# Splitting the kept-row loads and the output stores into two row ranges each, with new totals for their semaphores

A Trainium2 kernel in raw Bass, reviewed for correctness before it was run.

## The reference

~~~python
import jax, jax.numpy as jnp
from jax import lax
import numpy as np
D_MODEL = 1024
BATCH = 1
SEQ = 1024
DEPTH = 1
MIX_WIDTH = D_MODEL
POOL_WIDTH = MIX_WIDTH // 2
SGU_WIDTH = MIX_WIDTH - POOL_WIDTH
POOL_WINDOWS = (2, 4, 8, 16)
POOL_GROUPS = len(POOL_WINDOWS)
POOL_GROUP_DIM = POOL_WIDTH // POOL_GROUPS
SGU_CHUNK = 128
SGU_HEADS = 4
SGU_HEAD_DIM = SGU_WIDTH // SGU_HEADS
IN_PROJ_WIDTH = POOL_WIDTH + 2 * SGU_WIDTH
PEER_HEADS = 8
PEER_N_KEYS = 128
PEER_N_EXPERTS = PEER_N_KEYS * PEER_N_KEYS
PEER_D_KEY = 256
PEER_HALF = PEER_D_KEY // 2
PEER_TOPK = 16
PEER_TOKEN_BLOCK = 128
N_MOD = 6
EPS = 1e-6
kernel_name = "hybrid_pool_sgu_peer_adaln"
def rms_norm(x, g):
    xf = x.astype(jnp.float32)
    y = xf * lax.rsqrt(jnp.mean(xf * xf, axis=-1, keepdims=True) + EPS)
    return (y * g.astype(jnp.float32)).astype(x.dtype)
def layer_norm(x, g, b):
    xf = x.astype(jnp.float32)
    mu = jnp.mean(xf, axis=-1, keepdims=True)
    xc = xf - mu
    y = xc * lax.rsqrt(jnp.mean(xc * xc, axis=-1, keepdims=True) + EPS)
    return (y * g.astype(jnp.float32) + b.astype(jnp.float32)).astype(x.dtype)
def modulate(h, shift, scale):
    return h * (1 + scale) + shift
def pool_mixer(a, w_pool, pool_scale):
    B, S, _ = a.shape
    af = a.astype(jnp.float32).reshape(B, S, POOL_GROUPS, POOL_GROUP_DIM)
    cs = jnp.cumsum(af, axis=1)
    pos = jnp.arange(1, S + 1, dtype=jnp.float32)
    outs = []
    for g, w in enumerate(POOL_WINDOWS):
        c_g = cs[:, :, g]
        prev = jnp.pad(c_g, ((0, 0), (w, 0), (0, 0)))[:, :S]
        mean = (c_g - prev) / jnp.minimum(pos, float(w))[None, :, None]
        outs.append(mean - af[:, :, g])
    pooled = jnp.stack(outs, axis=2)
    y = jnp.einsum('bsgc,gcd->bsgd', pooled, w_pool.astype(jnp.float32))
    y = y.reshape(B, S, POOL_WIDTH) * pool_scale.astype(jnp.float32)
    return y.astype(a.dtype)
def spatial_gating(u, v, ln_g, ln_b, w_spatial, b_spatial):
    B, S, _ = u.shape
    n = S // SGU_CHUNK
    vn = layer_norm(v, ln_g, ln_b).astype(jnp.float32)
    vn = vn.reshape(B, n, SGU_CHUNK, SGU_HEADS, SGU_HEAD_DIM)
    mask = jnp.tril(jnp.ones((SGU_CHUNK, SGU_CHUNK), dtype=bool))
    w = jnp.where(mask[None], w_spatial.astype(jnp.float32), 0.0)
    mixed = jnp.einsum('hts,bnshc->bnthc', w, vn)
    mixed = mixed + b_spatial.astype(jnp.float32).T[None, None, :, :, None]
    uf = u.astype(jnp.float32).reshape(B, n, SGU_CHUNK, SGU_HEADS, SGU_HEAD_DIM)
    return (uf * mixed).reshape(B, S, SGU_WIDTH).astype(u.dtype)
def peer_ffn(h, w_query, sub_keys, expert_down, expert_up):
    B, S, D = h.shape
    tokens = h.reshape(-1, PEER_TOKEN_BLOCK, D)
    def block(xb):
        T = xb.shape[0]
        q = (xb @ w_query).astype(jnp.float32).reshape(T, PEER_HEADS, 2, PEER_HALF)
        scores = jnp.einsum('thpd,hpkd->thpk', q, sub_keys.astype(jnp.float32))
        s_top, i_top = lax.top_k(scores, PEER_TOPK)
        cand = s_top[:, :, 0, :, None] + s_top[:, :, 1, None, :]
        cand_idx = i_top[:, :, 0, :, None] * PEER_N_KEYS + i_top[:, :, 1, None, :]
        cand = cand.reshape(T, PEER_HEADS, PEER_TOPK * PEER_TOPK)
        cand_idx = cand_idx.reshape(T, PEER_HEADS, PEER_TOPK * PEER_TOPK)
        best, sel = lax.top_k(cand, PEER_TOPK)
        idx = jnp.take_along_axis(cand_idx, sel, axis=-1)
        gate = jax.nn.softmax(best, axis=-1)
        u_e = expert_down[idx]
        v_e = expert_up[idx]
        act = jax.nn.gelu(jnp.einsum('thkd,td->thk', u_e, xb).astype(jnp.float32), approximate=False)
        return jnp.einsum('thk,thkd->td', (gate * act).astype(xb.dtype), v_e)
    return lax.map(block, tokens).reshape(B, S, D)
def setup_inputs(seed: int = 0) -> dict:
    key = jax.random.key(seed)
    ks = jax.random.split(key, 20)
    f = jnp.float32
    D = D_MODEL
    L = DEPTH
    nrm = lambda k, shape, s: jax.random.normal(k, shape, f) * s
    return {
        "x": nrm(ks[0], (BATCH, SEQ, D), 1.0),
        "c": nrm(ks[1], (BATCH, D), 1.0),
        "w_ada": nrm(ks[2], (L, D, N_MOD * D), 0.5 * D ** -0.5),
        "b_ada": nrm(ks[3], (L, N_MOD * D), 0.02),
        "g_norm1": 1.0 + nrm(ks[4], (L, D), 0.05),
        "w_in": nrm(ks[5], (L, D, IN_PROJ_WIDTH), D ** -0.5),
        "w_pool": nrm(ks[6], (L, POOL_GROUPS, POOL_GROUP_DIM, POOL_GROUP_DIM), POOL_GROUP_DIM ** -0.5),
        "pool_scale": 1.0 + nrm(ks[7], (L, POOL_WIDTH), 0.1),
        "sgu_ln_g": 1.0 + nrm(ks[8], (L, SGU_WIDTH), 0.05),
        "sgu_ln_b": nrm(ks[9], (L, SGU_WIDTH), 0.02),
        "w_spatial": nrm(ks[10], (L, SGU_HEADS, SGU_CHUNK, SGU_CHUNK), SGU_CHUNK ** -0.5),
        "b_spatial": 1.0 + nrm(ks[11], (L, SGU_HEADS, SGU_CHUNK), 0.05),
        "w_out": nrm(ks[12], (L, MIX_WIDTH, D), MIX_WIDTH ** -0.5),
        "g_norm2": 1.0 + nrm(ks[13], (L, D), 0.05),
        "w_query": nrm(ks[14], (L, D, PEER_HEADS * PEER_D_KEY), D ** -0.5),
        "sub_keys": nrm(ks[15], (L, PEER_HEADS, 2, PEER_N_KEYS, PEER_HALF), PEER_HALF ** -0.5),
        "expert_down": nrm(ks[16], (L, PEER_N_EXPERTS, D), D ** -0.5),
        "expert_up": nrm(ks[17], (L, PEER_N_EXPERTS, D), PEER_HEADS ** -0.5),
        "g_final": 1.0 + nrm(ks[18], (D,), 0.05),
    }
def reference(x, c, w_ada, b_ada, g_norm1, w_in, w_pool, pool_scale, sgu_ln_g, sgu_ln_b, w_spatial, b_spatial, w_out, g_norm2, w_query, sub_keys, expert_down, expert_up, g_final):
    c_act = jax.nn.silu(c)
    for l in range(DEPTH):
        mod = jnp.einsum('bd,de->be', c_act, w_ada[l]) + b_ada[l]
        shift1, scale1, gate1, shift2, scale2, gate2 = jnp.split(mod[:, None, :], N_MOD, axis=-1)
        h = modulate(rms_norm(x, g_norm1[l]), shift1, scale1)
        proj = h @ w_in[l]
        a = proj[..., :POOL_WIDTH]
        u = proj[..., POOL_WIDTH:POOL_WIDTH + SGU_WIDTH]
        v = proj[..., POOL_WIDTH + SGU_WIDTH:]
        mixed = jnp.concatenate([
            pool_mixer(a, w_pool[l], pool_scale[l]),
            spatial_gating(u, v, sgu_ln_g[l], sgu_ln_b[l], w_spatial[l], b_spatial[l]),
        ], axis=-1)
        x = x + gate1 * (mixed @ w_out[l])
        h = modulate(rms_norm(x, g_norm2[l]), shift2, scale2)
        x = x + gate2 * peer_ffn(h, w_query[l], sub_keys[l], expert_down[l], expert_up[l])
    return rms_norm(x, g_final)
_drawn_inputs = setup_inputs
def setup_inputs(seed=0):
    import zlib
    import numpy as np
    out = dict(_drawn_inputs(seed))
    spreads = {}
    factors = {'g_norm1': 2.98,
     'pool_scale': 2.839,
     'sgu_ln_g': 6.421,
     'sgu_ln_b': 27.971,
     'b_spatial': 4.462,
     'g_norm2': 14.271}
    for name, (base, spread) in spreads.items():
        noise = np.random.default_rng([zlib.crc32(name.encode()), seed]).standard_normal(out[name].shape)
        drawn = base * np.exp(spread * noise) if base else spread * noise
        out[name] = __import__('jax').numpy.asarray(drawn.astype(out[name].dtype))
    for name, factor in factors.items():
        out[name] = (out[name] * factor).astype(out[name].dtype)
    return out
~~~

## The kernel before

This version passed the check below.

Parts that the change does not touch are left out, as marked.

~~~python
from contextlib import ExitStack
import numpy as np
import concourse.bass as bass
from concourse import mybir
F32 = mybir.dt.float32
U32 = mybir.dt.uint32
ALU = mybir.AluOpType
ACT = mybir.ActivationFunctionType
AX_X = mybir.AxisListType.X
P = 128
D = 1024
SEQ = 1024
TILES = SEQ // P
KC = D // P
HALF = 512
QUADS = 4
QROWS = P // QUADS
QCOLS = D // QUADS
POOL_WINDOWS = (2, 4, 8, 16)
GROUPS = len(POOL_WINDOWS)
HALO = max(POOL_WINDOWS)
IN_WIDTH = 3 * HALF
N_MOD = 6
SHIFT1, SCALE1, GATE1, SHIFT2, SCALE2, GATE2 = range(N_MOD)
HEADS = 8
SIDES = 2 * HEADS
KEYS = 128
TOPK = 16
SLOTS = HEADS * TOPK
EPS = 1e-6
LOWEST = -3.0e38
PAIR = 2
PAIRS = HEADS // PAIR
TURNS = TILES * PAIRS
TURN = PAIR * TOPK
GATHERS = TURN // QUADS
SIDE = KC * P + KEYS
RING_MIX = 7
RING = 9
RING_WORK = 6
MIX_TILES = 2
LATE_SLOT = 268
LATE_ORDER = (4, 5, 7, 8, 6, 0, 1, 2, 3)
ADA_STAGE = (0, 1, 0, 1, 0, 0)
ADA_FILL = (1, 1, 2, 2, 3, 4)
ROOT1, FACTOR1, SCALE_H, TURN_H, COPY_H = 0, 1, 2, 3, 4
PROJECT_V, NORM_V, ROOT_V, SCALE_V = 5, 9, 10, 12
PROJECT_A, PROJECT_U, SPATIAL, COPY_A, COPY_U = 9, 13, 14, 13, 21
WINDOWS, MEANS, GATED, POOLED, COPY_Y, PROJECT_OUT, RESIDUAL = 21, 22, 23, 24, 25, 25, 34
MIX_STEPS = RESIDUAL + 1
MIX_HEAD = PROJECT_A
MIX_AT = {1: -MIX_HEAD, 2: 31, 3: 70, 4: 109, 5: 150, 6: 190, 7: 230}
SCALE_W_SLOTS = (3, 6, 9, 12)
STATS2, ROOT2, NORM2, TURN_H2, COPY_H2 = 0, 1, 2, 3, 4
PREP_AT = [45, 36, 28] + [24] * (TILES - 3)
SCALE_SLOT, ADD_SLOT, SQUARE_SLOT, PAIR_SUM_SLOT, ROOT_SLOT, NORM_SLOT = 0, 3, 5, 7, 9, 11
END_LATER = [0, 10] + [0] * (TILES - 2)
SPLIT_SLOT = SLOTS * TILES - PAIR * PAIR * GATHERS
SPLIT_SCALE, SPLIT_ADD, SPLIT_SQUARE, SPLIT_PAIR, SPLIT_ROOT, SPLIT_NORM = 1, 3, 5, 7, 9, 11
ENDS = [(t, 0, QUADS) for t in range(TILES - 1)] + [(TILES - 1, 0, 2), (TILES - 1, 2, QUADS)]
KEPT_FROM = 3
TO_END_SLOT = 80
ROWS_STEP, SUM_STEP, GATE_STEP, SPREAD_STEP = 14, 15, 17, 18
ROUTE_STEPS = 19
EXP_SLOT, MOVE_SLOT = 11, 19
SIDES_BEFORE = (20, 15, 10, 5)
SIDES_CLOSE = (17, 13, 9, 5)
ROUTE_AT = [None, 2, 28, 50, 74, 98]
for _t in range(1, TILES):
    ROUTE_AT += [SLOTS * _t + s for s in (2, 28, 68, 94)][:2 if _t == TILES - 1 else 4]
HELD_FROM = 11
ROUTE_AT[HELD_FROM] = 289
ROUTINGS = [(0, (0,)), (0, (1,))] + [(e, tuple(range(PAIR))) for e in range(1, TURNS)]
HEAD_GATHERS = TOPK // QUADS
BATCHES = [((0, 1), (2,), (3,), (4,))]
BATCHES += [((PAIRS * t + 1, PAIRS * t + 2), (PAIRS * t + 3, PAIRS * t + 4)) for t in range(1, TILES)]
def head_range(heads, each):
    return slice(heads[0] * each, (heads[-1] + 1) * each)
C_IDENT = 0
C_QUADS = C_IDENT + P
C_IOTA = C_QUADS + P
C_OWN = C_IOTA + TOPK
C_EPS = C_OWN + QUADS
C_ALL = C_EPS + 1
def shape_constants():
    out = np.zeros((P, C_ALL), np.float32)
    s, t = np.arange(P)[:, None], np.arange(P)[None, :]
    out[:, C_IDENT:C_IDENT + P] = np.eye(P)
    out[:, C_QUADS:C_QUADS + P] = s % QROWS == t % QROWS
    out[:, C_IOTA:C_IOTA + TOPK] = np.arange(TOPK)
    out[:, C_OWN:C_OWN + QUADS] = s // QROWS == np.arange(QUADS)
    out[:, C_EPS] = EPS
    return out
# ... lines 94 to 97 left out
class Slot:
    def __init__(self, g, routing, group, column, segment):
# ... lines 100 to 102 left out
        self.fill, self.before = 0, None
        self.first = self.last = self.opens = False
def slot_table():
    table, starts = [], []
    for t in range(TILES):
        for n, routings in enumerate(BATCHES[t]):
            for group in range(QUADS):
                starts.append((len(table), t, group))
                of_group = [(r, ROUTINGS[r][0] % PAIRS, i) for r in routings
                            for i in range(GATHERS)[head_range(ROUTINGS[r][1], HEAD_GATHERS)]]
                for m, (r, q, i) in enumerate(of_group):
                    x = Slot(len(table), r, group, (group * PAIRS + q) * GATHERS + i, len(starts) - 1)
                    x.first = n == 0 and group % 2 == 0 and m == 0
                    x.last = n == len(BATCHES[t]) - 1 and m == len(of_group) - 1
                    x.opens = group == 0 and (m == 0 or of_group[m - 1][0] != r)
                    table.append(x)
    fills, last = [0] * RING, [None] * RING
# ... lines 120 to 124 left out
TABLE, SEGMENTS = slot_table()
FIRST_SIDES = {2: 4, 3: 5}
SIDE_BUFS = 3
SIDE_AT = {(ROUTE_AT[e] - (SIDES_CLOSE if e == HELD_FROM else SIDES_BEFORE)[b]): (e, b)
           for e in range(2, TURNS) for b in range(4)}
assert len(SIDE_AT) == 4 * (TURNS - 2)
def streamed(e):
    return e < HELD_FROM
def side_order():
    order, load_of, held_now, count = {}, {}, [], 0
    for e in range(TURNS):
# ... lines 136 to 140 left out
        for b, side in enumerate(own):
            order[e, b] = side
            if not streamed(e) or (e == 0 and b >= 2):
                continue
            if side not in dict(held_now):
# ... lines 146 to 149 left out
SIDE_OF, LOAD_OF = side_order()
FIRST_USE, LAST_USE = {}, {}
# ... lines 152 to 155 left out
ROWS_AT = {SHIFT2: 5, SCALE2: 13}
FIRST_H2_SLOTS = (21, 23)
def wide_bank_uses():
    uses = [(-4, ("moved", 0)), (-3, ("copy", 0, 0)), (-2, ("copy", 0, 1)), (-1, ("moved", 1))]
    uses += [(g + 2 * half, ("row", m, half)) for m, g in ROWS_AT.items() for half in range(2)]
    for k in range(1, len(SEGMENTS)):
        uses += [(SEGMENTS[k - 1][0] + 1 + 2 * half, ("copy", k, half)) for half in range(2)]
    for t in range(1, TILES):
# ... lines 164 to 167 left out
    for e in range(1, TURNS):
        g = ROUTE_AT[e] + MOVE_SLOT
        while g in taken or g + 1 in taken:
            g += 1
        taken |= {g, g + 1}
# ... lines 173 to 175 left out
WIDE_USE, WIDE_AT = wide_bank_uses()
def build(nc, x, w_ada, b_ada, columns, w_in, w_pool, pool_scale, w_spatial_t, b_spatial, w_out,
          sides, experts, g_final, constants, first_constants, x1_dram, out):
    with ExitStack() as ctx:
        def sb(name, shape, dt=F32):
            return ctx.enter_context(nc.sbuf_tensor(name, shape, dt))
        def sem(name):
            return ctx.enter_context(nc.semaphore(name))
# ... lines 184 to 282 left out
        ps_sum = ctx.enter_context(nc.psum_tensor("ps_sum", [P, QUADS, QCOLS], F32))
        ps_mod = ps_sum[:, :, :].rearrange("p g n -> p (g n)")
        ps_small = ctx.enter_context(nc.psum_tensor("ps_small", [P, HALF], F32))
# ... lines 286 to 289 left out
        ps_wide = ctx.enter_context(nc.psum_tensor("ps_wide", [P, HALF], F32))
        ps_turned2 = [bank[:, 0:QCOLS].rearrange("p (h t) -> p h t", t=P) for bank in (ps_small, ps_wide)]
        ps_m01 = ctx.enter_context(nc.psum_tensor("ps_m01", [P, D], F32))
        ps_m2 = ctx.enter_context(nc.psum_tensor("ps_m2", [P, HALF], F32))
        ps_m3 = ctx.enter_context(nc.psum_tensor("ps_m3", [P, HALF], F32))
# ... lines 295 to 310 left out
        s_x1f = sem("x1_final_loaded")
        s_x1k = [sem(f"x1_kept{i}_loaded") for i in range(2)]
        s_x1q = sem("x1_brought_to_end")
        s_x1_st = sem("x1_stored")
        s_out = sem("out_stored")
        s_side = [sem(f"side_buffer{i}_loaded") for i in range(SIDE_BUFS)]
        s_side0 = sem("first_sides_in_ring_loaded")
# ... lines 318 to 395 left out
        x_v = x.rearrange("b (t p) d -> (b t) p d", p=P)
        out_v = out.rearrange("b (t g k) (c n) -> (b t) c k g n", g=QUADS, k=QROWS, c=QUADS)
        x1_rows = x1_dram.rearrange("t (g k) (c n) -> t c k g n", g=QUADS, c=QUADS)
        block = ctx.enter_context(nc.Block())
        def quarter(c):
            return slice(c * QROWS, (c + 1) * QROWS)
        def mixer_steps(g):
            return [(t, g - at) for t, at in MIX_AT.items() if 0 <= g - at < MIX_STEPS]
# ... lines 404 to 412 left out
        def _(sp):
# ... lines 414 to 425 left out
                    sp.wait_ge(s_x1, t)
                sp.dma_start(x_buf[:, :], x_v[t]).then_inc(s_x, 16)
            def store_x1(t):
                sp.wait_ge(s_x1, t + 1)
                sp.dma_start(x1_dram[t], h_buf[:, :]).then_inc(s_x1_st, 16)
            def load_side(e, b):
                n = LOAD_OF[e, b]
                if n >= SIDE_BUFS:
                    before = LAST_USE[n - SIDE_BUFS]
                    sp.wait_ge(s_score, 4 * before[0] + before[1] + 1)
                sp.dma_start(side_buf[n % SIDE_BUFS], sides[SIDE_OF[e, b]]).then_inc(s_side[n % SIDE_BUFS], 16)
            def load_x1_next(t):
                sp.wait_ge(s_x1_st, 16 * (t + 1))
                if t >= KEPT_FROM:
                    if t < KEPT_FROM + 2:
                        sp.wait_ge(s_x1, TILES)
                    else:
                        sp.wait_ge(s_x1q, t - KEPT_FROM - 1)
                    sp.dma_start(x1_kept[t][:, :], x1_dram[t]).then_inc(s_x1k[t % 2], 16)
                    return
                if t >= 2:
                    sp.wait_ge(s_out, 64 * (t - 1))
                else:
                    sp.wait_ge(s_scaled_w, len(SCALE_W_SLOTS))
                    sp.wait_ge(s_x1_gated, 1)
                sp.dma_start(h2_next[:, :], x1_dram[t]).then_inc(s_x1n, 16)
            def load_x1_final(t):
                if t == 0:
                    sp.wait_ge(s_pooled, 5)
                elif t == 1:
                    sp.wait_ge(s_pooled, TILES)
                else:
                    sp.wait_ge(s_added, t)
                for c in range(QUADS):
                    sp.dma_start(x1_fin[quarter(c), :, :], x1_rows[t, c]).then_inc(s_x1f, 16)
            def store_out(n):
                t, first, end = ENDS[n]
                sp.wait_ge(s_final, n + 1)
                for c in range(QUADS):
                    sp.dma_start(out_v[t, c][:, first:end, :], y[quarter(c), first:end, :]).then_inc(s_out, 16)
            sp.dma_start(const[:, :], constants).then_inc(s_const, 16)
            load_x(0)
            load_ada(SHIFT1, 0)
            load_ada(SHIFT1, 1)
            load_ada(SCALE1, 0)
            load_ada(SCALE1, 1)
            sp.dma_start(w_sp_t[:, :], w_spatial_t).then_inc(s_small, 16)
            sp.dma_start(w_pool_sb[:, :].rearrange("p (g d) -> p g d", g=GROUPS),
                         w_pool.rearrange("l g c d -> c (l g) d")).then_inc(s_small, 16)
            sp.dma_start(sgu_bias[:, :, :].rearrange("p g t -> p (g t)"),
                         b_spatial.partition_broadcast(P)).then_inc(s_small, 16)
            sp.dma_start(pool_scale_row, pool_scale.partition_broadcast(P)).then_inc(s_small, 16)
            sp.dma_start(wide[:, 2 * HALF:3 * HALF], first_constants[:, 0:HALF]).then_inc(s_first, 16)
            sp.dma_start(tril_t, first_constants[:, HALF:HALF + P]).then_inc(s_first, 16)
            for n in range(3):
                sp.dma_start(w_in_sb[:, n, :, :], w_in[n]).then_inc(s_w_in[n], 16)
            sp.wait_ge(s_zero, 1)
            sp.dma_start(gate1[0:1, :], b_ada[GATE1 * D:(GATE1 + 1) * D].unsqueeze(0)).then_inc(s_b_ada, 16)
# ... lines 484 to 491 left out
            for c in range(QUADS):
                at = GATE2 * D + c * QCOLS
                sp.dma_start(gate2[quarter(c), :], b_ada[at:at + QCOLS].partition_broadcast(QROWS)).then_inc(s_gate2_b, 16)
                sp.dma_start(gf[quarter(c), :],
                             g_final[c * QCOLS:(c + 1) * QCOLS].partition_broadcast(QROWS)).then_inc(s_gf, 16)
            sp.wait_ge(s_acc, (SHIFT2 + 1) * KC)
            for b in range(2):
# ... lines 499 to 507 left out
            for g in range(TILES * SLOTS):
# ... lines 509 to 518 left out
                                sp.dma_start(held[n], sides[n]).then_inc(s_held[q == PAIRS - 1], 16)
                    if tile == 4 and g == at + MEANS + 1:
                        load_x1_final(0)
                    if tile == TILES - 1 and g == at + POOLED + 1:
                        load_x1_final(1)
                if g - 4 in SIDE_AT and SIDE_AT[g - 4] in LOAD_OF:
                    n = LOAD_OF[SIDE_AT[g - 4]]
                    if LAST_USE[n] == SIDE_AT[g - 4] and n + SIDE_BUFS in FIRST_USE:
                        load_side(*FIRST_USE[n + SIDE_BUFS])
                if t and s == ADD_SLOT + 1 and MIX_TILES <= t < KEPT_FROM:
                    load_x1_final(t)
                if t and s == NORM_SLOT + END_LATER[t] + 1:
                    store_out(t - 1)
                if t + 1 < TILES - 1 and s == PREP_AT[t] - 8:
                    load_x1_next(t + 1)
                if g == SPLIT_SLOT + SPLIT_NORM + 1:
                    store_out(TILES - 1)
            store_out(TILES)
            sp.wait_ge(s_out, 64 * (TILES + 1))
        @block.gpsimd
        def _(pool):
            nc.gpsimd.memset(a_t[:, :, 0:HALO], 0.0).then_inc(s_halo0, 1)
            nc.gpsimd.memset(gate1[:, :], 0.0).then_inc(s_zero, 1)
            pool.wait_ge(s_gate2_ps, 2)
            for x in TABLE:
                if x.opens:
                    pool.wait_ge(s_placed, x.routing + 1)
                if x.g == LATE_SLOT:
                    pool.wait_ge(s_o, TILES)
                if x.before is not None:
                    pool.wait_ge(s_free, x.before + 1)
                elif x.ring == RING - 1:
                    pool.wait_ge(s_score, 4 * HELD_FROM)
                elif x.ring in FIRST_SIDES.values():
                    pool.wait_ge(s_score, 4)
                nc.gpsimd.indirect_dma_start(
                    ring[x.ring], None, experts,
# ... lines 556 to 558 left out
        def _(pe):
# ... lines 560 to 565 left out
            def gate1_rows():
                pe.wait_ge(s_acc, KC * (GATE1 + 1))
                for n in range(2):
                    part = slice(n * HALF, (n + 1) * HALF)
                    nc.tensor.matmul(ps_mod[:, part], ones, gate1[:, part], start=True, stop=True).then_inc(s_mod_ps, 1)
            def quarter_sums(m, half, bank, done):
                pe.wait_ge(s_ada_w[2 * ADA_STAGE[m] + half], 16 * ADA_FILL[m])
                for k in range(4 * half, 4 * half + 4):
                    for c in range(QUADS):
                        last = nc.tensor.matmul(bank[quarter(c), :], c_rep[:, k, :],
                                                ada_stage[ADA_STAGE[m]][:, k, c * QCOLS:(c + 1) * QCOLS],
                                                start=(k == 0), stop=(k == KC - 1), skip_group_check=True)
                last.then_inc(done, 1)
            def shift2_split():
                pe.wait_ge(s_acc, KC * (SHIFT2 + 1))
                for c in range(QUADS):
                    last = nc.tensor.matmul(ps_shift2[quarter(c), :], ones[:, 0:QROWS],
                                            shift2[:, c * QCOLS:(c + 1) * QCOLS], start=True, stop=True)
                last.then_inc(s_shift2_ps, 1)
# ... lines 585 to 605 left out
            def spread_first_h2(k, half):
                group = SEGMENTS[k][2]
                pe.wait_ge(s_wide_sb, WIDE_USE["copy", k, half])
                for i in range(4 * half, 4 * half + 4):
                    for j in range(QUADS):
                        last = nc.tensor.matmul(ps_wide[quarter(j), i % 4 * P:(i % 4 + 1) * P],
                                                h2_t[:, i, quarter(group)], ident, start=True, stop=True)
                last.then_inc(s_wide_ps, 1)
            def mod2_row(m, half):
                part = slice(half * HALF, (half + 1) * HALF)
                pe.wait_ge(s_mod2_diag, m - SHIFT2 + 1)
                pe.wait_ge(s_wide_sb, WIDE_USE["row", m, half])
                nc.tensor.matmul(ps_wide[:, :], one_column.to_broadcast([P, P]), (shift2, scale2)[m - SHIFT2][:, part],
                                 start=True, stop=True).then_inc(s_wide_ps, 1)
            def mixer(n, t):
# ... lines 621 to 664 left out
                if n == SPATIAL:
# ... lines 666 to 668 left out
                    for g in range(GROUPS):
                        part = slice(g * P, (g + 1) * P)
                        last = nc.tensor.matmul(ps_sgu[:, part], vn[:, part], w_sp_t[:, part], start=True, stop=True)
                    last.then_inc(s_sgu, 1)
                if n == POOLED:
# ... lines 674 to 676 left out
                    for g in range(GROUPS):
                        part = slice(g * P, (g + 1) * P)
                        last = nc.tensor.matmul(ps_y[:, part], w_pool_sb[:, part], pooled_t[:, part],
                                                start=True, stop=True)
                    last.then_inc(s_y, 1)
                if PROJECT_OUT <= n < PROJECT_OUT + 8:
                    part, half, pair = (n - PROJECT_OUT) // 4, (n - PROJECT_OUT) // 2 % 2, (n - PROJECT_OUT) % 2
                    if n == PROJECT_OUT:
# ... lines 685 to 690 left out
                        if t == 1:
                            pe.wait_ge(s_scaled_w, len(SCALE_W_SLOTS))
                    if n == PROJECT_OUT + 4:
                        pe.wait_ge(s_ymix, t + 1)
# ... lines 695 to 708 left out
            def spread_h2(k, half):
# ... lines 710 to 717 left out
                pe.wait_ge(s_wide_sb, use)
                nc.tensor.matmul(ps_wide[:, :], quads[quarter(group), :],
                                 source[quarter(group), half * HALF:(half + 1) * HALF],
                                 start=True, stop=True).then_inc(s_wide_ps, 1)
            def query(e, b, half):
# ... lines 723 to 754 left out
            def move_choices(r):
# ... lines 756 to 760 left out
                for j in range(QUADS):
                    last = nc.tensor.matmul(moved[quarter(j), :, part], quad_rows, own[:, j, :, part],
                                            start=True, stop=True)
                last.then_inc(s_wide_ps, 1)
            def add_expert(x):
                if x.s == 0 and x.tile:
                    pe.wait_ge(s_scaled, x.tile)
                if x.g == 0:
                    pe.wait_ge(s_gate2, 1)
                pe.wait_ge(s_diag, x.g + 1)
                for c in range(QUADS):
                    last = nc.tensor.matmul(ps_sum[quarter(c), x.group, :], diag[:, x.ring, :],
                                            ring[x.ring][:, D + c * QCOLS:D + (c + 1) * QCOLS],
                                            start=x.first, stop=x.last, skip_group_check=True)
                last.then_inc(s_free, 1)
            def bring_x1(t):
                if t == TILES - 1:
                    pe.wait_ge(s_x1, TILES)
                else:
                    pe.wait_ge(s_x1k[t % 2], 16 * ((t - KEPT_FROM) // 2 + 1))
                if t == KEPT_FROM:
                    pe.wait_ge(s_x1, TILES)
                else:
                    pe.wait_ge(s_added, t)
                for g in range(QUADS):
                    for c in range(QUADS):
                        last = nc.tensor.matmul(ps_x1[quarter(c), g, :], ident[:, quarter(g)],
                                                x1_kept[t][:, c * QCOLS:(c + 1) * QCOLS], start=True, stop=True)
                last.then_inc(s_x1q, 1)
            def pair_sum(n):
                t, first, end = ENDS[n]
                pe.wait_ge(s_ssq3, QUADS * t + end)
                pe.wait_ge(s_wide_sb, WIDE_USE["pair", n])
                nc.tensor.matmul(ps_pair[:, first:end], quads, stat[:, 8 + first:8 + end],
                                 start=True, stop=True).then_inc(s_wide_ps, 1)
            def side(e, b):
                query(e, b, 0)
                query(e, b, 1)
# ... lines 799 to 850 left out
            for x in TABLE:
# ... lines 852 to 870 left out
                for what, at in WIDE_AT.items():
                    if x.g == at and what[0] == "moved":
                        move_choices(what[1])
                if x.tile >= KEPT_FROM and x.s == TO_END_SLOT:
                    bring_x1(x.tile)
                if x.tile and x.s == PAIR_SUM_SLOT + END_LATER[x.tile]:
# ... lines 877 to 1060 left out
        def _(dve):
            nc.vector.memset(ones, 1.0).then_inc(s_ones, 1)
            dve.wait_ge(s_cact, 1)
            nc.vector.tensor_copy(c_rep, c_act[:, :].unsqueeze(2).to_broadcast([P, KC, QROWS])).then_inc(s_c_rep, 1)
            def sum_ada(m, halves=(0, 1)):
                stage, total, base = ada_stage[ADA_STAGE[m]], totals[m], KC * m
                rows = m == GATE1
                for half in halves:
                    dve.wait_ge(s_ada_w[2 * ADA_STAGE[m] + half], 16 * ADA_FILL[m])
                    for k in range(4 * half, 4 * half + 4):
                        if k == 0 and m == GATE1:
                            dve.wait_ge(s_b_ada, 16)
                        if k == 0 and not rows:
                            step = nc.vector.tensor_scalar(total, stage[:, k, :], c_act[:, k:k + 1], None, ALU.mult)
                        else:
# ... lines 1076 to 1152 left out
            def residual(t):
                dve.wait_ge(s_o, t + 1)
                if t == 0:
                    dve.wait_ge(s_mod, 2)
                    for half in range(2):
                        part = slice(half * HALF, (half + 1) * HALF)
                        last = nc.vector.tensor_tensor(h_buf[:, part], ps_out[half], gate1[:, part], ALU.mult)
                    last.then_inc(s_x1_gated, 1)
# ... lines 1161 to 1163 left out
                for half in range(2):
                    part = slice(half * HALF, (half + 1) * HALF)
                    last = nc.vector.tensor_tensor(h_buf[:, part], ps_out[half], x_buf[:, part], ALU.add)
                last.then_inc(s_x1, 1)
# ... lines 1168 to 1190 left out
                    dve.wait_ge(s_u_sb, t + 1)
                    if t == 0:
                        dve.wait_ge(s_bias, 1)
                    for g in range(GROUPS):
                        last = nc.vector.scalar_tensor_tensor(out=mixed_t[:, GROUPS + g, :],
                                                              in0=ps_sgu[:, g * P:(g + 1) * P],
                                                              scalar=ln_g[:, g:g + 1], in1=sgu_bias[:, g, :],
                                                              op0=ALU.mult, op1=ALU.add)
                    last.then_inc(s_gated, 1)
                    dve.wait_ge(s_gated, t + 1)
                    nc.vector.tensor_tensor(h_buf[:, HALF:D], h_buf[:, HALF:D], u_t, ALU.mult).then_inc(s_mixed, 1)
                if n == RESIDUAL:
                    residual(t)
            def stats2(t):
                source = x1_kept[t] if t >= KEPT_FROM else h2_next if t else h_buf
                if t == TILES - 1:
                    dve.wait_ge(s_x1, TILES)
                elif t >= KEPT_FROM:
                    dve.wait_ge(s_x1k[t % 2], 16 * ((t - KEPT_FROM) // 2 + 1))
                elif t:
                    dve.wait_ge(s_x1n, 16 * t)
                else:
                    dve.wait_ge(s_x1, 1)
                for half in range(2):
                    last = nc.vector.bn_stats(h2_stats[:, half, :], source[:, half * HALF:(half + 1) * HALF])
                last.then_inc(s_stats2, 1)
                dve.wait_ge(s_stats2, 3 * t + 1)
                nc.vector.bn_aggr(h2_mean_var[:, :], h2_stats[:, :, :].rearrange("p h s -> p (h s)")).then_inc(s_stats2, 1)
                dve.wait_ge(s_stats2, 3 * t + 2)
                nc.vector.scalar_tensor_tensor(out=stat[:, 3:4], in0=h2_mean_var[:, 0:1], scalar=h2_mean_var[:, 0:1],
                                               in1=h2_mean_var[:, 1:2], op0=ALU.mult, op1=ALU.add).then_inc(s_stats2, 1)
            def first_factor2():
                dve.wait_ge(s_root2, 1)
                nc.vector.reciprocal(stat[:, 5:6], stat[:, 4:5]).then_inc(s_norm2, 1)
            def copy_split2():
                dve.wait_ge(s_shift2_ps, 1)
                nc.vector.tensor_copy(split2[0], ps_shift2).then_inc(s_split2, 1)
# ... lines 1228 to 1238 left out
                dve.wait_ge(s_mod2, 3)
                for row, columns in ((shift2, shift2_cols), (scale2, scale2_cols)):
                    nc.vector.tensor_tensor(row[:, :].rearrange("p (c t) -> p c t", c=KC),
                                            ident.unsqueeze(1).to_broadcast([P, KC, P]),
                                            columns.unsqueeze(2).to_broadcast([P, KC, P]),
                                            ALU.mult).then_inc(s_mod2_diag, 1)
            def first_h2(step):
                if step == 0:
                    dve.wait_ge(s_x1_turned, 1)
                    dve.wait_ge(s_wide_sb, WIDE_USE["row", SCALE2, 1] + 1)
                    nc.vector.tensor_tensor(h2_cur[:, :], h2_cur[:, :], scale2[:, :], ALU.mult).then_inc(s_first_h2, 1)
                else:
                    dve.wait_ge(s_first_h2, 1)
                    nc.vector.tensor_tensor(h2_cur[:, :], h2_cur[:, :], shift2[:, :], ALU.add).then_inc(s_first_h2, 1)
            def norm2(t):
                source, target = x1_kept[t] if t >= KEPT_FROM else h2_next, h2_next
                dve.wait_ge(s_root2, t + 1)
                if t >= KEPT_FROM:
                    dve.wait_ge(s_out, 64 * (t - 1))
                nc.vector.reciprocal(stat[:, 5:6], stat[:, 4:5]).then_inc(s_norm2, 1)
                dve.wait_ge(s_norm2, 2 * t)
                nc.vector.scalar_tensor_tensor(out=target[:, :], in0=source[:, :], scalar=stat[:, 5:6],
                                               in1=scale2[:, :], op0=ALU.mult, op1=ALU.mult).then_inc(s_norm2, 1)
                dve.wait_ge(s_norm2, 2 * t + 1)
                nc.vector.tensor_tensor(target[:, :], target[:, :], shift2[:, :], ALU.add).then_inc(s_h2, 1)
            def route_step(n, r):
                e, heads = ROUTINGS[r]
                part, flat = head_range(heads, 1), head_range(heads, TOPK)
                own_sides = range(2 * heads[0], 2 * heads[-1] + 2)
                exp_v = expd[:, :].rearrange("p (h k) -> p h k", h=PAIR)[:, part, :]
                base = ROUTE_STEPS * r
                if n == 0:
                    dve.wait_ge(s_score_sb, 4 * e + own_sides[-1] + 1)
                    for b in own_sides:
                        last = nc.vector.max(top_s[:, b, 0:8], score[:, b, :])
                    last.then_inc(s_route, 1)
                    return
# ... lines 1276 to 1286 left out
                elif n == 4:
                    rows = head_range(heads, 2)
                    nc.vector.tensor_copy(top_f[:, rows, :], top_i[:, rows, :])
                    s_v4 = top_s[:, :, :].rearrange("p (h e) k -> p h e k", e=2)
                    for i in heads:
# ... lines 1292 to 1308 left out
                elif n == 9:
                    nc.vector.tensor_single_scalar(sel_ab[:, 0, part, :], sel[:, part, :], 4, ALU.logical_shift_right)
                    nc.vector.tensor_single_scalar(sel_ab[:, 1, part, :], sel[:, part, :], TOPK - 1, ALU.bitwise_and)
                    last = nc.vector.tensor_tensor(
                        logits[:, :].rearrange("p (h k) -> p h k", h=PAIR)[:, part, :],
                        best[:, part, :], best[:, part, 0:1].to_broadcast([P, len(heads), TOPK]), ALU.subtract)
                elif n == 10:
                    last = nc.vector.tensor_copy(sel_f[:, :, part, :], sel_ab[:, :, part, :])
# ... lines 1317 to 1344 left out
                elif n == GATE_STEP:
                    last = nc.vector.tensor_tensor(
                        chosen[:, 1, :].rearrange("p (h k) -> p h k", h=PAIR)[:, part, :], exp_v,
                        sums[:, 1, part].unsqueeze(2).to_broadcast([P, len(heads), TOPK]), ALU.mult)
                elif n == SPREAD_STEP and len(heads) == PAIR:
                    both = chosen[:, :, :].rearrange("p e s -> p (e s)")
                    last = nc.vector.tensor_tensor(
# ... lines 1352 to 1362 left out
            def place_choices(r):
# ... lines 1364 to 1366 left out
                moved = ps_moved.rearrange("p (g e i) -> p e g i", g=QUADS, e=2)
                columns = slice(e % PAIRS * GATHERS + part.start, e % PAIRS * GATHERS + part.stop)
                nc.vector.tensor_copy(expert_rows[:, :, columns], moved[:, 0, :, part]).then_inc(s_placed, 1)
                nc.vector.tensor_copy(gate[:, :, columns], moved[:, 1, :, part]).then_inc(s_wide_sb, 1)
            def dot(x):
                dve.wait_ge(s_row[x.ring], 16 * x.fill)
                if x.g == SEGMENTS[x.segment][0]:
                    dve.wait_ge(s_wide_sb, WIDE_USE["copy", x.segment, 1] + 1)
                down = ring[x.ring][:, 0:D]
                nc.vector.tensor_tensor_reduce(down, down, h2_spread[x.segment % 2], 1.0, 0.0, ALU.mult, ALU.add,
                                               act_in[:, x.g % TURN:x.g % TURN + 1]).then_inc(s_dots, 1)
            def take_h2(t):
                dve.wait_ge(s_h2, t)
                dve.wait_ge(s_wide_ps, max(WIDE_USE["copy", k, 1] + 1 for k in range(len(SEGMENTS))
                                           if SEGMENTS[k][0] <= t * SLOTS))
                nc.vector.tensor_copy(h2_cur[:, :], h2_next[:, :]).then_inc(s_h2c, 1)
            def scale_sums(n):
                t, first, end = ENDS[n]
                dve.wait_ge(s_free, SLOTS * (t + 1) if end == QUADS else SPLIT_SLOT)
                if t + 1 < TILES:
                    dve.wait_ge(s_h2c, t + 1)
                else:
                    dve.wait_ge(s_out, 64 * t)
                nc.vector.tensor_tensor(y[:, first:end, :], ps_sum[:, first:end, :],
                                        gate2[:, :].unsqueeze(1).to_broadcast([P, end - first, QCOLS]),
                                        ALU.mult).then_inc(s_scaled, 1)
            def add_residual2(n):
                t, first, end = ENDS[n]
                dve.wait_ge(s_scaled, n + 1)
                if t >= KEPT_FROM:
                    dve.wait_ge(s_x1q, t - KEPT_FROM + 1)
                    x1_end = ps_x1
                else:
                    dve.wait_ge(s_x1f, 64 * (t + 1))
                    x1_end = x1_fin
                part = y[:, first:end, :]
                nc.vector.tensor_tensor(part, part, x1_end[:, first:end, :], ALU.add).then_inc(s_added, 1)
            def normalize(n):
                _, first, end = ENDS[n]
                dve.wait_ge(s_wide_sb, WIDE_USE["pair", n] + 1)
                nc.vector.reciprocal(stat[:, 16 + first:16 + end], stat[:, 12 + first:12 + end]).then_inc(s_rms3, 1)
                dve.wait_ge(s_rms3, n + 1)
                if n == 0:
                    dve.wait_ge(s_gf, 64)
                for g in range(first, end):
                    last = nc.vector.scalar_tensor_tensor(out=y[:, g, :], in0=y[:, g, :], scalar=stat[:, 16 + g:17 + g],
                                                          in1=gf[:, :], op0=ALU.mult, op1=ALU.mult)
# ... lines 1414 to 1475 left out
def kernel(x, c, w_ada, b_ada, g_norm1, w_in, w_pool, pool_scale, sgu_ln_g, sgu_ln_b, w_spatial, b_spatial,
           w_out, g_norm2, w_query, sub_keys, expert_down, expert_up, g_final):
    import concourse.bacc as bacc
    from concourse.bass_utils import run_bass_kernel_spmd
    rows = np.ascontiguousarray
    def as_columns(v):
        return np.asarray(v).reshape(-1, P).T
# ... lines 1483 to 1485 left out
    arrays = {
        "x": rows(x),
        "w_ada": rows(np.transpose(np.asarray(w_ada)[0].reshape(P, 2, 4, N_MOD, D), (3, 1, 0, 2, 4))),
        "b_ada": rows(b_ada).reshape(-1),
        "columns": rows(np.concatenate([
            as_columns(b_rows[SHIFT1]), as_columns(b_rows[SCALE1]), as_columns(g_norm1), as_columns(sgu_ln_g),
            as_columns(sgu_ln_b), np.asarray(c).reshape(P, KC), as_columns(g_norm2), as_columns(b_rows[SHIFT2]),
            as_columns(b_rows[SCALE2])], axis=1)),
        "w_in": rows(np.transpose(np.asarray(w_in)[0].reshape(KC, P, 3, HALF)[:, :, [2, 0, 1], :], (2, 1, 0, 3))),
        "w_pool": rows(w_pool), "pool_scale": rows(pool_scale).reshape(-1),
        "w_spatial_t": rows(np.transpose(np.asarray(w_spatial)[0], (2, 0, 1))).reshape(P, GROUPS * P),
        "b_spatial": rows(b_spatial).reshape(-1),
        "w_out": rows(np.transpose(np.asarray(w_out)[0].reshape(KC, P, D), (1, 0, 2))),
        "sides": np.concatenate([query_sides, key_sides], axis=2),
        "experts": np.concatenate([np.asarray(expert_down)[0], np.asarray(expert_up)[0]], axis=1),
        "g_final": rows(g_final).reshape(-1),
        "constants": shape_constants(), "first_constants": first_tile_constants(),
    }
    nc = bacc.Bacc("TRN2", target_bir_lowering=False, num_devices=1, dynamic_dma_scratch_size=4096)
    handles = [nc.dram_tensor(name, a.shape, F32, kind="ExternalInput").ap() for name, a in arrays.items()]
    x1_dram = nc.dram_tensor("x1_scratch", (TILES, P, D), F32).ap()
    out = nc.dram_tensor("out", (1, SEQ, D), F32, kind="ExternalOutput").ap()
    build(nc, *handles, x1_dram, out)
    result = run_bass_kernel_spmd(nc, [arrays], core_ids=[0])
    return result.results[0]["out"]
~~~

## The change

The kept loads, which bring the stored mid-layer rows of tiles 3 to 6 back into SBUF, and half of the per-quarter output stores, are each cut into a large part (120 or 30 rows) and a small remainder (8 or 2 rows). Both large row counts divide by 15 and not by 16, so those transfers use fewer DMA engines than a full-height one. The two stores that stay whole and the last tile keep their old form. Every wait on the two affected semaphores is restated in the new totals, 32 per kept load and `STORED` per stored tile.

~~~diff
--- before.py
+++ after.py
@@ -56,8 +56,11 @@
 SCALE_SLOT, ADD_SLOT, SQUARE_SLOT, PAIR_SUM_SLOT, ROOT_SLOT, NORM_SLOT = 0, 3, 5, 7, 9, 11
 END_LATER = [0, 10] + [0] * (TILES - 2)
 SPLIT_SLOT = SLOTS * TILES - PAIR * PAIR * GATHERS
 SPLIT_SCALE, SPLIT_ADD, SPLIT_SQUARE, SPLIT_PAIR, SPLIT_ROOT, SPLIT_NORM = 1, 3, 5, 7, 9, 11
+FEW_ROWS, FEW_QROWS = 120, 30
+WHOLE_STORES = (2, 3)
+STORED = 16 * (2 * QUADS - len(WHOLE_STORES))
 ENDS = [(t, 0, QUADS) for t in range(TILES - 1)] + [(TILES - 1, 0, 2), (TILES - 1, 2, QUADS)]
 KEPT_FROM = 3
 TO_END_SLOT = 80
 ROWS_STEP, SUM_STEP, GATE_STEP, SPREAD_STEP = 14, 15, 17, 18
@@ -440,12 +443,13 @@
                     if t < KEPT_FROM + 2:
                         sp.wait_ge(s_x1, TILES)
                     else:
                         sp.wait_ge(s_x1q, t - KEPT_FROM - 1)
-                    sp.dma_start(x1_kept[t][:, :], x1_dram[t]).then_inc(s_x1k[t % 2], 16)
+                    for rows in (slice(0, FEW_ROWS), slice(FEW_ROWS, P)):
+                        sp.dma_start(x1_kept[t][rows, :], x1_dram[t][rows, :]).then_inc(s_x1k[t % 2], 16)
                     return
                 if t >= 2:
-                    sp.wait_ge(s_out, 64 * (t - 1))
+                    sp.wait_ge(s_out, STORED * (t - 1))
                 else:
                     sp.wait_ge(s_scaled_w, len(SCALE_W_SLOTS))
                     sp.wait_ge(s_x1_gated, 1)
                 sp.dma_start(h2_next[:, :], x1_dram[t]).then_inc(s_x1n, 16)
@@ -461,9 +465,13 @@
             def store_out(n):
                 t, first, end = ENDS[n]
                 sp.wait_ge(s_final, n + 1)
                 for c in range(QUADS):
-                    sp.dma_start(out_v[t, c][:, first:end, :], y[quarter(c), first:end, :]).then_inc(s_out, 16)
+                    cut = QROWS if c in WHOLE_STORES or t == TILES - 1 else FEW_QROWS
+                    for lo, hi in ((0, cut), (cut, QROWS)):
+                        if lo < hi:
+                            sp.dma_start(out_v[t, c][lo:hi, first:end, :],
+                                         y[c * QROWS + lo:c * QROWS + hi, first:end, :]).then_inc(s_out, 16)
             sp.dma_start(const[:, :], constants).then_inc(s_const, 16)
             load_x(0)
             load_ada(SHIFT1, 0)
             load_ada(SHIFT1, 1)
@@ -533,9 +541,9 @@
                     load_x1_next(t + 1)
                 if g == SPLIT_SLOT + SPLIT_NORM + 1:
                     store_out(TILES - 1)
             store_out(TILES)
-            sp.wait_ge(s_out, 64 * (TILES + 1))
+            sp.wait_ge(s_out, STORED * (TILES - 1) + 2 * 16 * QUADS)
         @block.gpsimd
         def _(pool):
             nc.gpsimd.memset(a_t[:, :, 0:HALO], 0.0).then_inc(s_halo0, 1)
             nc.gpsimd.memset(gate1[:, :], 0.0).then_inc(s_zero, 1)
@@ -776,9 +784,9 @@
             def bring_x1(t):
                 if t == TILES - 1:
                     pe.wait_ge(s_x1, TILES)
                 else:
-                    pe.wait_ge(s_x1k[t % 2], 16 * ((t - KEPT_FROM) // 2 + 1))
+                    pe.wait_ge(s_x1k[t % 2], 32 * ((t - KEPT_FROM) // 2 + 1))
                 if t == KEPT_FROM:
                     pe.wait_ge(s_x1, TILES)
                 else:
                     pe.wait_ge(s_added, t)
@@ -1205,9 +1213,9 @@
                 source = x1_kept[t] if t >= KEPT_FROM else h2_next if t else h_buf
                 if t == TILES - 1:
                     dve.wait_ge(s_x1, TILES)
                 elif t >= KEPT_FROM:
-                    dve.wait_ge(s_x1k[t % 2], 16 * ((t - KEPT_FROM) // 2 + 1))
+                    dve.wait_ge(s_x1k[t % 2], 32 * ((t - KEPT_FROM) // 2 + 1))
                 elif t:
                     dve.wait_ge(s_x1n, 16 * t)
                 else:
                     dve.wait_ge(s_x1, 1)
@@ -1253,9 +1261,9 @@
             def norm2(t):
                 source, target = x1_kept[t] if t >= KEPT_FROM else h2_next, h2_next
                 dve.wait_ge(s_root2, t + 1)
                 if t >= KEPT_FROM:
-                    dve.wait_ge(s_out, 64 * (t - 1))
+                    dve.wait_ge(s_out, STORED * (t - 1))
                 nc.vector.reciprocal(stat[:, 5:6], stat[:, 4:5]).then_inc(s_norm2, 1)
                 dve.wait_ge(s_norm2, 2 * t)
                 nc.vector.scalar_tensor_tensor(out=target[:, :], in0=source[:, :], scalar=stat[:, 5:6],
                                                in1=scale2[:, :], op0=ALU.mult, op1=ALU.mult).then_inc(s_norm2, 1)
@@ -1385,9 +1393,9 @@
                 dve.wait_ge(s_free, SLOTS * (t + 1) if end == QUADS else SPLIT_SLOT)
                 if t + 1 < TILES:
                     dve.wait_ge(s_h2c, t + 1)
                 else:
-                    dve.wait_ge(s_out, 64 * t)
+                    dve.wait_ge(s_out, STORED * t)
                 nc.vector.tensor_tensor(y[:, first:end, :], ps_sum[:, first:end, :],
                                         gate2[:, :].unsqueeze(1).to_broadcast([P, end - first, QCOLS]),
                                         ALU.mult).then_inc(s_scaled, 1)
             def add_residual2(n):
~~~

## The check

The check is the build for the chip, then a run in the instruction-level simulator with its race detector on. The run must end, and the outputs must be finite and agree with the reference within bounds. The ways it can end:

A. it passes
B. a data race: two accesses to the same memory (SBUF, PSUM or DRAM) that nothing orders, a PSUM bank conflict among them
C. a semaphore race: a wait that different increments can meet, or an increment or clear that is not ordered with a wait and can change what the wait sees
D. deadlock or hang: instructions wait on each other for ever, whether the build finds the cycle, the simulator stops, or the run times out
E. NaN or inf turns up in an output or on the way
F. wrong values: finite, but they differ from the reference by more than the check allows
G. a read of memory that was never written or still holds another tile's data, or an access out of bounds
H. the build refuses the kernel: no space, an operand or instruction that the hardware rules do not allow, or a check of the builder such as low-precision accumulation
I. the chip stops the program with an error

## The review, before the run

The change moves the same bytes in more DMAs. The risks are semaphore totals, gaps or overlaps between parts, and waits left at the old scale.

**`s_out` increments.** For tiles 0 to 6, quarters 0 and 1 have `cut = 30` and issue two DMAs each. Quarters 2 and 3 have `cut = 32`; their second range is (32, 32), which `if lo < hi` drops. That makes six DMAs, or 96, and `STORED = 16 * (2 * 4 - 2)` is 96. Tile 7 has two entries in `ENDS`, each with four whole DMAs, so 64 + 64 = 128. The final wait, `STORED * (TILES - 1) + 2 * 16 * QUADS`, is 672 + 128 = 800, exactly the total issued.

**`s_out` waits.**
- `load_x1_next(2)` waits for 96, all of tile 0. It sits at tile 1 slot 28, after `store_out(0)` at slot 22, so SP does not block itself.
- `norm2(t)` for t from 3 to 7 waits for 96(t−1), the stores of tiles 0 to t−2. `store_out(t-2)` is issued at slot 12 of tile t−1, and that needs nothing from `norm2(t)`.
- `scale_sums` for tile 7 waits for 672, the stores of tiles 0 to 6. Its second entry repeats a wait that DVE has already passed.

**Can later increments meet an earlier wait?** `store_out(t-1)` needs `s_final`, hence `scale_sums(t-1)`. That waits for `s_h2c` at t, which follows `take_h2(t)` and so `norm2(t)`. No part of tile t−1's store can be in flight while `norm2(t)` is still waiting. Each threshold is the full sum of everything issued, so a small part landing early cannot stand in for a large one.

**`s_x1k`.** Each load now adds 32. Tiles 3 and 5 use semaphore 1, tiles 4 and 6 use semaphore 0, and `load_x1_next` stops at tile 6. `32 * ((t - KEPT_FROM) // 2 + 1)` gives 32, 32, 64, 64 for tiles 3 to 6, in both `bring_x1` and `stats2`. Tile 7 takes the `s_x1` branch in both. Tile 5's load waits for `s_x1q` ≥ 1, set by `bring_x1(3)`, which has itself waited for 32. Tile 6 likewise follows `bring_x1(4)`. The two loads on one semaphore therefore do not overlap.

**Partial completion.** The Trainium skill's DMA page says an HWDGE transfer on fewer than 16 engines has its remaining counts written at once. With k = 15, 8 or 2 the count therefore rises early, but 32 or 96 is still reached only when every part has landed. No wait uses an intermediate value.

**Coverage and aliasing.** Rows 0:120 and 120:128 cover 128 partitions once. Rows 0:30 and 30:32 cover each quarter once, and the SBUF slice `c * QROWS + lo:c * QROWS + hi` matches `out_v[t, c][lo:hi, ...]`. No byte is written twice, none is skipped, and no new uninitialised read appears.

**Shapes and build rules.** `out_v[t, c]` is [32, 4, 256], sliced on g as before and now on k too. Starts at partitions 30, 62 and 120 belong to DMAs, not compute operands. Transfers stay plain fp32 from SP, with DRAM runs of at least 1 KiB. The names `rows`, `cut`, `lo` and `hi` are local.

**DRAM ordering.** Both parts of a kept load follow the single `sp.wait_ge(s_x1_st, 16 * (t + 1))`, on the same in-order SP stream. Both also follow the buffer-reuse wait.

**Numerics.** No arithmetic changes.

**Least trusted place.** The part of the ACT program not shown would matter if it waited on `s_out` or `s_x1k` at the old scale. In the visible flow, y and `h2_next` are rewritten only by DVE or by SP loads, and `x1_kept` is read by DVE and PE. Every such wait shown has been rescaled, so ACT has no evident need for either semaphore.

Chances: A 93%, B 2%, C 1.5%, D 1%, E 0.2%, F 0.5%, G 0.5%, H 1%, I 0.3%.

Forecast: A.

## The result

The version passed the check. It also gave the right result on a Trainium2 chip.

## Which parts matter

Each of these was run through the same check:

- the change without its part at lines 444 to 447 (from `sp.dma_start(x1_kept[t][:, :], x1_dram[t]).then_inc(s_x1k[t % 2], 16)`) of the kernel before: failed with a semaphore race ("SemaphoreRace: SP (I-188) waits for semaphore $123 out_stored >= 64, which can be met by SP (I-180) (incremented it to 16), SP (I-181) (incremented it to 32), SP (I-182) (incremented it to 48), SP (I-183) (incremented it to 64) and also by SP (I-182) (incremented it to 48), SP (I-183) (incremented it to 64), SP (I-184) (incremented it to 80), SP (I-185) (incremented it to 96): on hardware the wait may pass after either.")
- the change without its part at lines 465 to 537 (from `sp.dma_start(out_v[t, c][:, first:end, :], y[quarter(c), first:end, :]`) of the kernel before: deadlocked ("DeadlockException: Deadlock detected! / simulate(): machine quiescent with 54 timeline(s) still parked — deadlock: /   core 0 I-15161: parked on SemWait { wait: SyncWait { sync_type: semaphore, id: 205, ant_name: Some("dots_ready"), wait_mode: sem_ge_imm, wait_value: Some(166), wait_reg: None }, receive_overhead_ns: 8 }")
- the change without its part at lines 1257 to 1389 (from `dve.wait_ge(s_out, 64 * (t - 1))`) of the kernel before: failed with a semaphore race ("SemaphoreRace: DVE (I-24318) waits for semaphore $123 out_stored >= 128, which can be met by SP (I-243) (incremented it to 112), SP (I-244) (incremented it to 128) and also by SP (I-247) (incremented it to 176), SP (I-248) (incremented it to 192): on hardware the wait may pass after either.")

## Why

**Totals on `s_out`.** For tiles 0 to 6, quarters 0 and 1 take `cut = FEW_QROWS` and issue two DMAs each, and quarters 2 and 3 issue one each. Six increments of 16 make 96, which is `STORED`. Tile 7 stores eight whole quarters over its two entries and adds 128. The end wait is 672 + 128 = 800, everything issued. As long as no later increment can be issued before they have all landed, a wait for the sum of all increments issued so far can be met in only one way, whichever part lands first.

The run without lines 465 to 537 keeps four stores per tile (64) while the waits in `load_x1_next`, `norm2` and `scale_sums` ask for the new multiples of 96; it also puts the end wait back to 576. In SP's code order, `store_out(0)` comes at tile 1 slot 22, `load_x1_next(2)` at tile 1 slot 28, and `store_out(1)` at tile 2 slot 12. The waiter in `load_x1_next(2)` needs 96 with 64 issued, and the next increments stand behind it in SP's own stream. By that count SP waits for itself. The instruction named in the message is parked on `dots_ready`, so it would be a downstream victim; the message printed does not name the SP wait.

**Waits at the old scale.** Two runs show the opposite slip, in which the stores are split but a wait is not rescaled.
- Without lines 444 to 447, `load_x1_next(2)` asks for 64. Tile 0's six stores, I-180 to I-185, take the count from 16 to 96, so different sets of four can meet it. This run also reverts the `x1_kept` split, but the `s_out` race is what stopped it.
- Without lines 1257 to 1389, DVE asks for 128. That is 64 × (3 − 1), the wait in `norm2(3)`; the only other DVE wait on `s_out` printed, in `scale_sums`, would be 448. Tile 1's six stores run from 112 to 192, so 128 proves nothing about all of them.

**Later stores cannot fill an earlier wait.** From tile 3 on, `norm2(t)` waits for the stores of tiles 0 to t−2. `store_out(t-1)` waits for `s_final`, which must follow `scale_sums(t-1)`. That waits for `s_h2c` ≥ t, raised by `take_h2(t)`, which waits for `s_h2` from `norm2(t)`.

**Totals on `s_x1k`.** Each kept load adds 32. Tiles 3 and 5 share one semaphore, tiles 4 and 6 the other, and `32 * ((t - KEPT_FROM) // 2 + 1)` gives 32, 32, 64, 64.

Tile 5's load waits for `s_x1q` ≥ 1, after `bring_x1(3)`. PE has by then passed `pe.wait_ge(s_scaled, x.tile)` for tile 3. That increment comes from `scale_sums(2)`, which waits for `s_h2c` ≥ 3 and so follows `norm2(3)` and `stats2(3)` on DVE. Both waits for tile 3's load, on PE and on DVE, have therefore passed.

Tile 6's load waits for `s_x1q` ≥ 2. `bring_x1(4)` first waits for `s_added` ≥ 4, which follows `stats2(4)`.

**Coverage.** Rows 0:120 with 120:128, and 0:30 with 30:32, cover each destination once.

**Not settled.** No run isolates the `s_x1k` waits in `bring_x1` and `stats2`. That leaving them at 16 would race, as the old `s_out` waits did, is not run. Dropping `t == TILES - 1` from `cut` would make tile 7 add 192 against an end wait sized for 128; that is also not run. The printed results give no timings.

## On a chip

A simulator pass leaves open how the count climbs on the chip: the Trainium skill's DMA page says a hardware-generated DMA on fewer than 16 engines has its missing counts written at once, so only the full total means that all data has landed. The printed waits on `s_out` and `s_x1k` use only full totals, and the chip run gave the right result; whether the simulator models those early counts rests on nothing shown.

## The review in hindsight

The forecast was right. The deciding step was counting six stores per tile and comparing that with every `s_out` wait: "Each threshold is the full sum of everything issued, so a small part landing early cannot stand in for a large one." The runs with old thresholds failed in just that way, and the unsplit stores deadlocked.

One thing is left unstated in the `s_x1k` paragraph. Its conclusion "The two loads on one semaphore therefore do not overlap" does follow from `bring_x1`, since `bring_x1(3)` has waited for all 32 before tile 5's load can start. But `stats2` on DVE waits on the same semaphore and, with `norm2`, reads the loaded rows, and the paragraph does not order these before the next load; whether that load reuses the buffer is not printed. The chain that orders them is in printed lines: `pe.wait_ge(s_scaled, x.tile)` on PE, then `s_h2c` and `s_h2` back to `norm2(3)`; for tile 4, `s_added`.

## What to carry to other kernels

When one DMA is split into several on the same semaphore, recount the increments per trip and rescale every wait on every engine. An old threshold left behind became a semaphore race, and a new threshold over unsplit transfers became a deadlock. Make each wait equal to the full sum issued so far, unless the later increments can be issued only after the counted ones have all landed, since an intermediate count does not otherwise tell which bytes have landed. For each waiting engine, show that the next increments cannot be issued before its wait has passed or before the counted ones have all landed.
